# A change to a kernel

A Trainium2 kernel in Tile. Each change is traced through the code before it is run; then its result is given, and at the end why.

## The inputs

From the reference program:

~~~python
D_MODEL = 2048
BATCH = 1
SEQ = 256
DEPTH = 2
MEM_LEN = 256
HEAD_DIM = 128
MIX_W = D_MODEL
MEM_HEADS = 4
MEM_W = MEM_HEADS * HEAD_DIM
POOL_W = MIX_W - MEM_W
POOL_WINDOWS = (2, 4, 8, 16)
POOL_GROUPS = len(POOL_WINDOWS)
POOL_GC = POOL_W // POOL_GROUPS
NSA_W = MIX_W - MEM_W
NSA_HEADS = NSA_W // HEAD_DIM
NSA_KV_HEADS = 4
NSA_GROUP = NSA_HEADS // NSA_KV_HEADS
NSA_KV_W = NSA_KV_HEADS * HEAD_DIM
CMP_LEN = 32
CMP_STRIDE = 16
CMP_HID = 256
SEL_LEN = 64
SEL_TOPK = 16
WINDOW = 512
Q_CHUNK = 32
ROT_DIM = HEAD_DIM // 4
ROPE_THETA = 500000.0
NORM_EPS = 1e-6
FORCE_SCORE = 1e4
NEG_INF = -1e30
kernel_name = "yoco_pool_nsa_memory_hybrid"
_drawn_inputs = setup_inputs
def setup_inputs(seed: int = 0) -> dict:
    key = jax.random.key(seed)
    ks = jax.random.split(key, 20)
    n_a = DEPTH // 2
    n_b = DEPTH - n_a
    f32 = jnp.float32
    def w(k, shape, fan_in):
        return jax.random.normal(k, shape, f32) * (fan_in ** -0.5)
    def gain(k, shape):
        return 1.0 + 0.05 * jax.random.normal(k, shape, f32)
    x = jax.random.normal(ks[0], (BATCH, SEQ, D_MODEL), f32)
    mem = jax.random.normal(ks[1], (BATCH, MEM_LEN, D_MODEL), f32)
    offs = jax.random.randint(ks[2], (BATCH, 1), 0, 1024, dtype=jnp.int32)
    positions = (offs + jnp.arange(SEQ, dtype=jnp.int32)[None, :]).astype(jnp.int32)
    b_in_w = 2 * NSA_W + 3 * NSA_HEADS + 2 * MEM_W
    return {
        "x": x,
        "mem": mem,
        "positions": positions,
        "norm_g": gain(ks[3], (DEPTH, D_MODEL)),
        "mem_norm_g": gain(ks[4], (DEPTH, D_MODEL)),
        "w_mem_kv": w(ks[5], (DEPTH, D_MODEL, 2 * MEM_W), D_MODEL),
        "w_out": w(ks[6], (DEPTH, MIX_W, D_MODEL), MIX_W),
        "a_w_in": w(ks[7], (n_a, D_MODEL, 2 * POOL_W + 2 * MEM_W), D_MODEL),
        "a_w_pool": w(ks[8], (n_a, POOL_GROUPS, POOL_GC, POOL_GC), POOL_GC),
        "a_pool_scale": gain(ks[9], (n_a, POOL_W)),
        "b_w_in": w(ks[10], (n_b, D_MODEL, b_in_w), D_MODEL),
        "kv_norm_g": gain(ks[11], (D_MODEL,)),
        "w_kv": w(ks[12], (D_MODEL, 6 * NSA_KV_W), D_MODEL),
        "cmp_pe": 0.1 * jax.random.normal(ks[13], (2, CMP_LEN, HEAD_DIM), f32),
        "cmp_w1": w(ks[14], (2, CMP_LEN * HEAD_DIM, CMP_HID), CMP_LEN * HEAD_DIM),
        "cmp_w2": w(ks[15], (2, CMP_HID, HEAD_DIM), CMP_HID),
        "final_g": gain(ks[16], (D_MODEL,)),
    }
def setup_inputs(seed=0):
    import zlib
    import numpy as np
    out = dict(_drawn_inputs(seed))
    spreads = {}
    factors = {'mem_norm_g': 8.0, 'kv_norm_g': 8.0, 'cmp_pe': 4.576}
    for name, (base, spread) in spreads.items():
        noise = np.random.default_rng([zlib.crc32(name.encode()), seed]).standard_normal(out[name].shape)
        drawn = base * np.exp(spread * noise) if base else spread * noise
        out[name] = __import__('jax').numpy.asarray(drawn.astype(out[name].dtype))
    for name, factor in factors.items():
        out[name] = (out[name] * factor).astype(out[name].dtype)
    return out
~~~

## The kernel

This version passes the check below.

~~~python
import math
from collections import deque
import numpy as np
import concourse.bass as bass
import concourse.tile as tile
from concourse import mybir
from concourse._compat import with_exitstack
F32 = mybir.dt.float32
F32R = mybir.dt.float32r
BF16 = mybir.dt.bfloat16
I32 = mybir.dt.int32
AF = mybir.ActivationFunctionType
ALU = mybir.AluOpType
AX = mybir.AxisListType
PSUM = bass.MemoryType.PSUM
DRAM = bass.MemoryType.DRAM
P = 128
S = 256
D = 2048
KT = D // P
HD = 128
SCALE = HD ** -0.5
EPS = 1e-6
NEG = -2.0 ** 100
POOL_WINDOWS = (2, 4, 8, 16)
NCMP = 15
MAGIC = 12582912.0
C_BT = 0
BT_W = 144 + 128
C_M1 = C_BT + 4 * BT_W
C_MC = C_M1 + 256
C_RV = C_MC + 32
C_INV = C_RV + 2
C_N = C_INV + 16
def const_array():
    c = np.zeros((P, C_N), np.float32)
    t = np.arange(S)
    for gi, win in enumerate(POOL_WINDOWS):
        s_ = np.arange(S)[:, None]
        b = ((s_ <= t) & (s_ > t - win)) / np.minimum(t + 1, win) - (s_ == t)
        o = C_BT + gi * BT_W
        c[:, o:o + 144] = b[:128, :144]
        c[:, o + 144:o + BT_W] = b[128:, 128:]
    p = np.arange(P)[:, None]
    c[:, C_M1:C_M1 + 256] = np.where(np.arange(256)[None, :] <= p + 128, 0.0, NEG)
    n = np.arange(16)[None, :]
    for a in range(2):
        ok = (n < NCMP) & (16 * n + 31 <= p + 128 * a)
        c[:, C_MC + 16 * a:C_MC + 16 * a + 16] = np.where(ok, 0.0, NEG)
        c[:, C_RV + a] = (p[:, 0] + 128 * a) >= 31
    c[:, C_INV:C_INV + 16] = (500000.0 ** (-np.arange(16, dtype=np.float64) * 2.0 / 32)).astype(np.float32)[None, :]
    return c
def first_array(inputs):
    rows = [np.asarray(inputs[n]).reshape(-1, P) for n in ("mem_norm_g", "norm_g", "kv_norm_g", "a_pool_scale", "cmp_pe")]
    return np.ascontiguousarray(np.concatenate([np.eye(P, dtype=np.float32)] + [r.T for r in rows], axis=1))
@with_exitstack
def tile_trunk(ctx, tc, x, mem, xt, memt, positions, w_mem_kv, w_out, a_w_in, a_w_pool, b_w_in, w_kv, cmp_w1, cmp_w2,
               final_g, first, consts, out):
    nc = tc.nc
    V, A, G, T = nc.vector, nc.scalar, nc.gpsimd, nc.tensor
    def pool(name, bufs, **kw):
        return ctx.enter_context(tc.tile_pool(name=name, bufs=bufs, **kw))
    cp = pool("cp", 1)
    big = pool("big", 2)
    wr = pool("wr", 4)
    wsp = pool("wsp", 4)
    kvp = pool("kvp", 1)
    wk = pool("wk", 2)
    sm = pool("sm", 4)
    pj = pool("pj", 4, space=PSUM)
    ms = pool("ms", 3, space=PSUM)
    ot = pool("ot", 1, space=PSUM)
    dr = pool("dr", 1, space=DRAM)
    def f32(ap):
        return ap.bitcast(F32)
    bg = deque()
    def pump():
        while bg:
            try:
                return next(bg[0])
            except StopIteration:
                bg.popleft()
    def flush(upto=None):
        while bg and (upto is None or upto in bg):
            pump()
    def later(gen):
        bg.append(gen)
        return gen
    def natural():
        return wk.tile([P, 2, 512], F32, name="nat", tag="nat", bufs=3)
    def pst(name):
        return ms.tile([P, 512], F32, name=name, tag="ms")
    def qpair():
        return [wk.tile([P, S], F32R, name=f"q{i}", tag="q", bufs=6) for i in range(2)]
    def split_scaled(hi, lo, src, scale):
        A.activation(hi, src, AF.Copy, scale=scale)
        V.scalar_tensor_tensor(lo, src, scale, f32(hi), op0=ALU.mult, op1=ALU.subtract)
    def split(hi, lo, src):
        A.copy(hi, src)
        V.tensor_tensor(out=lo, in0=src, in1=f32(hi), op=ALU.subtract)
    def mm3(o, s, m, start, stop, **kw):
        T.matmul(o, s[0], m[1], start=start, stop=False, **kw)
        T.matmul(o, s[0], m[0], start=False, stop=False, **kw)
        T.matmul(o, s[1], m[0], start=False, stop=stop, **kw)
    def wload(src, gain=None, dst=None, parts=1):
        a, n = src.shape[1], src.shape[2]
        raw = wr.tile([P, 1024], F32, name="raw")[:, 0:a * n].rearrange("p (a n) -> p a n", n=n)
        for i in range(parts):
            i_ = slice(i * a // parts, (i + 1) * a // parts)
            nc.sync.dma_start(raw[:, i_, :], src[:, i_, :])
        wh, wl = dst or [wsp.tile([P, 1024], F32R, name=z)[:, 0:a * n].rearrange("p (a n) -> p a n", n=n)
                         for z in ("wh", "wl")]
        if gain is None:
            split(wh, wl, raw)
        else:
            for i in range(a):
                split_scaled(wh[:, i, :], wl[:, i, :], raw[:, i, :], gain[:, i:i + 1])
        return wh, wl
    def project(w, c0, nw, xs, gain=None, groups=None, pp=None, done=True, pre=None):
        wv = w.rearrange("(kt p) n -> p kt n", p=P)
        fresh = pp is None
        if fresh:
            pp = [pj.tile([P, 512], F32, name=f"pp{s}", tag="pp")[:, 0:nw] for s in range(2)]
        groups = list(range(KT // 2)) if groups is None else groups
        for i, kg in enumerate(groups):
            if pre:
                pre(kg)
            wt = wload(wv[:, 2 * kg:2 * kg + 2, c0:c0 + nw], gain[:, 2 * kg:2 * kg + 2] if gain is not None else None, parts=2 if pre and kg == 0 else 1)
            for a in range(2):
                k = 2 * kg + a
                first = fresh and i == 0 and a == 0
                last = done and i == len(groups) - 1 and a == 1
                for s in range(2):
                    r = slice(s * P, (s + 1) * P)
                    mm3(pp[s], [z[:, r] for z in xs[k]], [z[:, a, :] for z in wt], first, last)
            pump()
        return pp
    def rstd_of(ss, name):
        n = ss.shape[1]
        v = cp.tile([P, n], F32, name=name + "_v")
        V.reduce_sum(v, ss, axis=AX.X)
        V.tensor_scalar(v, v, 1.0 / D, EPS, op0=ALU.mult, op1=ALU.add)
        r = cp.tile([P, n], F32, name=name)
        G.tensor_tensor(out=r, in0=v, in1=mhalf.to_broadcast([P, n]), op=ALU.pow)
        return r
    def big_pair(name):
        h = big.tile([P, KT, S], F32R, name=name + "h", tag="bigh")
        l = big.tile([P, KT, S], F32R, name=name + "l", tag="bigl")
        return [(h[:, k, :], l[:, k, :]) for k in range(KT)]
    def square_sum(src, acc):
        jk = wk.tile([P, 512], BF16, name="sqj", tag="sqj", bufs=1)[:, 0:src.shape[1]]
        A.activation(jk, src, AF.Square, accum_out=acc)
    def two_T(nat, k0, dst, gain=None):
        ps = pst("psT").rearrange("p (a s) -> p a s", s=S)
        n = len(dst)
        for a in range(n):
            for t in range(2):
                T.transpose(ps[:, a, t * P:(t + 1) * P], nat[:, t, (k0 + a) * P:(k0 + a + 1) * P], ident)
        for a in range(n):
            if gain is None:
                split(*dst[a], ps[:, a, :])
            else:
                split_scaled(*dst[a], ps[:, a, :], gain[:, a:a + 1])
    def rows_scaled(pp, r, nw):
        nat = natural()
        for t in range(2):
            A.activation(nat[:, t, 0:nw], pp[t][:, 0:nw], AF.Copy, scale=r[:, t:t + 1])
        return nat
    def silu_gate(pp, r, nw):
        gn = natural()
        for t in range(2):
            A.activation(gn[:, t, 0:nw], pp[t], AF.Silu, scale=r[:, t:t + 1])
        return gn
    def values(pp, r, vv):
        for t in range(2):
            split_scaled(vv[0][:, t, :], vv[1][:, t, :], pp[t], r[:, t:t + 1])
    def keys_T(nat, hi, lo):
        for h0 in (0, 2):
            ps = pst("psH").rearrange("p (a s) -> p a s", s=S)
            for a in range(2):
                for t in range(2):
                    T.transpose(ps[:, a, t * P:(t + 1) * P], nat[:, t, (h0 + a) * P:(h0 + a + 1) * P], ident)
            split(hi[:, h0:h0 + 2], lo[:, h0:h0 + 2], ps.rearrange("p a (t m) -> p a t m", m=P))
            yield
    def q_T(nat, h):
        ps = pst("psQ")[:, 0:S]
        for t in range(2):
            T.transpose(ps[:, t * P:(t + 1) * P], nat[:, t, h * P:(h + 1) * P], ident)
        q = qpair()
        split(q[0], q[1], ps)
        return q
    def gate_T(gn, h):
        ps = pst("psG")[:, 0:S]
        for t in range(2):
            T.transpose(ps[:, t * P:(t + 1) * P], gn[:, t, h * P:(h + 1) * P], ident)
        gt = wk.tile([P, S], F32, name="gt", tag="gt", bufs=4)
        A.copy(gt, ps)
        return gt
    def gated_out(o, gt, yh, yl):
        y = wk.tile([P, S], F32, name="yf", tag="yf", bufs=2)
        V.tensor_tensor(out=y, in0=o, in1=gt, op=ALU.mult)
        A.copy(yh, y)
        G.tensor_tensor(out=yl, in0=y, in1=f32(yh), op=ALU.subtract)
    def mem_attention(qn, gn, kT, vv, ys):
        qs, gt, pms = {}, {}, {}
        def scores(h):
            sc = pst("scm").rearrange("p (t m) -> p t m", m=S)
            for t in range(2):
                r = slice(t * P, (t + 1) * P)
                mm3(sc[:, t, :], [z[:, r] for z in qs[h]], [z[:, h, :] for z in kT], True, True)
            mx = sm.tile([P, 2], F32, name="mmx")
            V.reduce_max(mx, sc, axis=AX.X)
            V.tensor_scalar(mx, mx, -SCALE, None, op0=ALU.mult)
            pm = wk.tile([P, 800], F32, name="pm", tag="pm", bufs=2)[:, 0:512].rearrange("p (t m) -> p t m", m=S)
            su = sm.tile([P, 2], F32, name="msu")
            for t in range(2):
                A.activation(pm[:, t, :], sc[:, t, :], AF.Exp, bias=mx[:, t:t + 1], scale=SCALE,
                             accum_out=su[:, t:t + 1])
            V.reciprocal(su, su)
            for t in range(2):
                V.tensor_scalar(pm[:, t, :], pm[:, t, :], su[:, t:t + 1], None, op0=ALU.mult)
            pms[h] = pm
        def transposed(h):
            ps = pst("ptm").rearrange("p (a s) -> p a s", s=S)
            for m in range(2):
                for t in range(2):
                    T.transpose(ps[:, m, t * P:(t + 1) * P], pms[h][:, t, m * P:(m + 1) * P], ident)
            pt = [wk.tile([P, 2, S], F32R, name=f"pA{i}", tag=f"pA{i}") for i in range(2)]
            split(*pt, ps)
            pms[h] = pt
        def outs(h):
            o = ot.tile([P, 512], F32, name="o_m", tag="ot")[:, 0:S]
            for m in range(2):
                mm3(o, [z[:, m, h * HD:(h + 1) * HD] for z in vv], [z[:, m, :] for z in pms[h]], m == 0, m == 1)
            gated_out(o, gt[h], *ys[h])
        qs[0] = q_T(qn, 0)
        yield
        for i in range(5):
            if i < 4:
                scores(i)
                yield
            if i + 1 < 4:
                qs[i + 1] = q_T(qn, i + 1)
            if i < 4:
                gt[i] = gate_T(gn, i)
                yield
            if i:
                transposed(i - 1)
                yield
                outs(i - 1)
                yield
    fst = cp.tile([P, 128 + 156], F32, name="fst")
    nc.scalar.dma_start(fst, first)
    ident, cols = fst[:, 0:128], fst[:, 128:]
    memg = [cols[:, 0:16], cols[:, 16:32]]
    ng = [cols[:, 32:48], cols[:, 48:64]]
    kvg = cols[:, 64:80]
    psc = cols[:, 80:92]
    pecol = [cols[:, 92:124], cols[:, 124:156]]
    cst = cp.tile([P, C_N], F32, name="cst")
    mask1 = cst[:, C_M1:C_M1 + 256]
    mask0 = cst[:, C_M1 + 128:C_M1 + 256]
    invf = cst[:, C_INV:C_INV + 16]
    mhalf = cp.tile([P, 1], F32, name="mhalf")
    G.memset(mhalf, -0.5)
    posi = cp.tile([P, 3], I32, name="posi")
    G.memset(posi, 0)
    wz = wk.tile([P, 512], BF16, name="wz", tag="sqj", bufs=1)
    V.memset(wz, 0.0)
    wo = ot.tile([P, 512], F32, name="wo", tag="ot")
    for i in range(11):
        T.matmul(wo, wz[:, 0:128], wz, start=i == 0, stop=i == 10)
    trig = cp.tile([P, 3, 2, 32], F32, name="trig")
    def rotary_tables():
        nc.sync.dma_start(cst, consts)
        nc.sync.dma_start(posi[:, 0:2], positions.rearrange("o (t p) -> p (o t)", p=P))
        for g in range(4):
            nc.sync.dma_start(posi[16 * g:16 * g + NCMP, 2:3],
                              positions[0, 31:31 + 16 * NCMP - 15:16].rearrange("(n o) -> n o", o=1))
        yield
        yield
        posf = cp.tile([P, 3], F32, name="posf")
        V.tensor_copy(posf, posi)
        ang = wk.tile([P, 48], F32, name="ang", tag="rp1", bufs=1)
        kk = wk.tile([P, 48], F32, name="kk", tag="rp2", bufs=1)
        for a in range(3):
            V.tensor_scalar(ang[:, 16 * a:16 * a + 16], invf, posf[:, a:a + 1], None, op0=ALU.mult)
        V.tensor_scalar(kk, ang, 1.0 / (2 * math.pi), MAGIC, op0=ALU.mult, op1=ALU.add)
        V.tensor_scalar(kk, kk, -MAGIC, None, op0=ALU.add)
        yield
        rem = 2 * math.pi
        for bits in (5, 14, 22, None):
            piece = rem if bits is None else math.floor(rem * 2 ** bits) / 2 ** bits
            rem -= piece
            V.scalar_tensor_tensor(ang, kk, -piece, ang, op0=ALU.mult, op1=ALU.add)
        V.tensor_scalar(ang, ang, 3.1415925, -3.1415925, op0=ALU.min, op1=ALU.max)
        yield
        angv = ang.rearrange("p (a j) -> p a j", j=16)
        sn = cp.tile([P, 3, 16], F32, name="sn")
        A.activation(sn, angv, AF.Sin)
        hs = cp.tile([P, 3, 16], F32, name="hs")
        A.activation(hs, angv, AF.Sin, scale=0.5)
        V.tensor_tensor(out=hs, in0=hs, in1=hs, op=ALU.mult)
        V.tensor_scalar(trig[:, :, 0, 0:16], hs, -2.0, 1.0, op0=ALU.mult, op1=ALU.add)
        V.tensor_scalar(trig[:, :, 0, 16:32], hs, -2.0, 1.0, op0=ALU.mult, op1=ALU.add)
        V.tensor_scalar(trig[:, :, 1, 0:16], sn, -1.0, None, op0=ALU.mult)
        V.tensor_copy(trig[:, :, 1, 16:32], sn)
        yield
    def rope(v, h, a0, na, np_=P):
        cb = trig[:np_, a0:a0 + na, 0, :].unsqueeze(2).to_broadcast([np_, na, h, 32])
        sl = trig[:np_, a0:a0 + na, 1, 0:16].unsqueeze(2).to_broadcast([np_, na, h, 16])
        sh = trig[:np_, a0:a0 + na, 1, 16:32].unsqueeze(2).to_broadcast([np_, na, h, 16])
        t1 = wk.tile([P, 2, 4, 32], F32, name="rp1", tag="rp1", bufs=1)[:np_, 0:na, 0:h, :]
        t2 = wk.tile([P, 2, 4, 32], F32, name="rp2", tag="rp2", bufs=1)[:np_, 0:na, 0:h, :]
        V.tensor_tensor(out=t1, in0=v[:, :, :, 0:32], in1=cb, op=ALU.mult)
        V.tensor_tensor(out=t2[:, :, :, 0:16], in0=v[:, :, :, 16:32], in1=sl, op=ALU.mult)
        V.tensor_tensor(out=t2[:, :, :, 16:32], in0=v[:, :, :, 0:16], in1=sh, op=ALU.mult)
        V.tensor_tensor(out=v[:, :, :, 0:32], in0=t1, in1=t2, op=ALU.add)
    def heads(nat, n):
        return nat[:, :, 0:n * HD].rearrange("p t (h d) -> p t h d", d=HD)
    memT = big_pair("mt")
    mv = mem[0].rearrange("(t p) d -> p t d", p=P)
    mss = cp.tile([P, 2, 4], F32, name="mss")
    def split_T(src, c, n, dst, gain=None):
        rt = natural().rearrange("p t n -> p (t n)")[:, 0:n * S].rearrange("p (k s) -> p k s", s=S)
        nc.sync.dma_start(rt, src[:, c:c + n, :])
        for i in range(n):
            if gain is None:
                split(*dst[c + i], rt[:, i, :])
            else:
                split_scaled(*dst[c + i], rt[:, i, :], gain[:, c + i:c + i + 1])
    def pre_mem(kg):
        split_T(memt, 2 * kg, 2, memT)
    def squares(src, acc):
        for c in range(4):
            xn = natural()
            nc.sync.dma_start(xn, src[:, :, c * 512:(c + 1) * 512])
            yield
            for t in range(2):
                square_sum(xn[:, t, :], acc[:, t, c:c + 1])
            yield
    kT0 = kvp.tile([P, 2, 4, S], F32R, name="ak", tag="ak")
    v0 = kvp.tile([P, 2, 2, 512], F32R, name="av", tag="av")
    kT0, v0 = [kT0[:, i] for i in range(2)], [v0[:, i] for i in range(2)]
    pp = project(w_mem_kv[0], 0, 512, memT, memg[0], pre=pre_mem)
    sq = later(squares(mv, mss))
    p1 = project(w_mem_kv[0], 512, 512, memT, memg[0])
    flush(sq)
    rm = rstd_of(mss, "rm")
    later(keys_T(rows_scaled(pp, rm, 512), *[z.rearrange("p h (t m) -> p h t m", m=P) for z in kT0]))
    x0 = big_pair("x0")
    xv = x[0].rearrange("(t p) d -> p t d", p=P)
    xss = cp.tile([P, 2, 4], F32, name="xss")
    def x_parts():
        for c in range(0, KT, 4):
            split_T(xt, c, 4, x0, ng[0])
            yield
    values(p1, rm, v0)
    later(rotary_tables())
    later(x_parts())
    later(squares(xv, xss))
    kT1 = kvp.tile([P, 2, 4, S], F32R, name="bk", tag="bk")
    v1 = kvp.tile([P, 2, 2, 512], F32R, name="bv", tag="bv")
    kT1, v1 = [kT1[:, i] for i in range(2)], [v1[:, i] for i in range(2)]
    pp = project(w_mem_kv[1], 0, 512, memT, memg[1])
    later(keys_T(rows_scaled(pp, rm, 512), *[z.rearrange("p h (t m) -> p h t m", m=P) for z in kT1]))
    pp = project(w_mem_kv[1], 512, 512, memT, memg[1])
    values(pp, rm, v1)
    flush()
    rx = rstd_of(xss, "rx")
    y0 = big_pair("y0")
    qn = rows_scaled(project(a_w_in[0], 3072, 512, x0), rx, 512)
    gn = silu_gate(project(a_w_in[0], 3584, 512, x0), rx, 512)
    later(mem_attention(qn, gn, kT0, v0, y0[12:]))
    def pooled(g, un, ds_, wps):
        bt = cst[:, C_BT + g * BT_W:C_BT + (g + 1) * BT_W]
        wpv = a_w_pool[0, g].rearrange("(a p) n -> p a n", p=P)
        for c in range(3):
            pool_, tags = (kvp, ("vc0", "vc1")) if c == 2 else (wk, ("pB0", "pB1"))
            dst = [pool_.tile([P, 512], F32R, name=f"wp{i}", tag=tags[i])[:, 0:384]
                   .rearrange("p (a n) -> p a n", n=384) for i in range(2)]
            wps.append(wload(wpv[:, c:c + 1, :], dst=dst))
            ps = pst("pool")[:, 0:S]
            c_ = slice(c * P, (c + 1) * P)
            T.matmul(ps[:, 0:144], un[:, 0, c_], bt[:, 0:144], start=True, stop=False, skip_group_check=True)
            T.matmul(ps[:, 128:256], un[:, 1, c_], bt[:, 144:272], start=False, stop=True, skip_group_check=True)
            d = qpair()
            split(d[0], d[1], ps)
            ds_.append(d)
            yield
    def mixed(g, sg, ds_, wps):
        for t in range(2):
            ps = pst("mix")[:, 0:384]
            r = slice(t * P, (t + 1) * P)
            for c in range(3):
                mm3(ps, [z[:, r] for z in ds_[c]], [z[:, 0, :] for z in wps[c]], c == 0, c == 2)
            V.tensor_tensor(out=sg[:, t, 0:384], in0=ps, in1=sg[:, t, 0:384], op=ALU.mult)
            yield
        for c0, n in ((0, 2), (2, 1)):
            k = 3 * g + c0
            two_T(sg, c0, y0[k:k + n], psc[:, k:k + n])
            yield
    for g in range(4):
        un = rows_scaled(project(a_w_in[0], 384 * g, 384, x0), rx, 384)
        if g == 0:
            flush()
        ds_, wps = [], []
        pl = later(pooled(g, un, ds_, wps))
        sg = silu_gate(project(a_w_in[0], 1536 + 384 * g, 384, x0), rx, 384)
        flush(pl)
        mx_ = later(mixed(g, sg, ds_, wps))
    h1d = dr.tile([S, D], F32, name="h1d")
    h1v = h1d.rearrange("(t p) d -> p t d", p=P)
    ov = out[0].rearrange("(t p) d -> p t d", p=P)
    h1 = big_pair("h1")
    ss1 = cp.tile([P, 2, 4], F32, name="ss1")
    def h1_T(xr, c):
        yield
        for j in range(2):
            k = 4 * c + 2 * j
            two_T(xr, 2 * j, h1[k:k + 2])
            yield
    for c in range(4):
        n_ = slice(c * 512, (c + 1) * 512)
        if c == 0:
            pp = project(w_out[0], 0, 512, y0, groups=[6, 7, 0, 1, 2, 3], done=False)
            flush()
            pp = project(w_out[0], 0, 512, y0, groups=[4, 5], pp=pp)
        else:
            pp = project(w_out[0], c * 512, 512, y0)
        xr = natural()
        nc.sync.dma_start(xr, xv[:, :, n_])
        for t in range(2):
            V.tensor_tensor(out=xr[:, t, :], in0=pp[t], in1=xr[:, t, :], op=ALU.add)
            square_sum(xr[:, t, :], ss1[:, t, c:c + 1])
        nc.gpsimd.dma_start(h1v[:, :, n_], xr)
        later(h1_T(xr, c))
    bw = b_w_in[0]
    pp = project(bw, 3108, 512, h1, ng[1], groups=[0, 1, 2, 3, 4, 5], done=False)
    flush()
    pp = project(bw, 3108, 512, h1, ng[1], groups=[6, 7], pp=pp)
    r1 = rstd_of(ss1, "r1")
    nr1 = cp.tile([P, 2], F32, name="nr1")
    V.tensor_scalar(nr1, r1, -1.0, None, op0=ALU.mult)
    y1 = big_pair("y1")
    qn = rows_scaled(pp, r1, 512)
    gn = silu_gate(project(bw, 3620, 512, h1, ng[1]), r1, 512)
    later(mem_attention(qn, gn, kT1, v1, y1[12:]))
    kcn = kvp.tile([64, 128], F32, name="kcn")
    vs = kvp.tile([P, 2, 2, 512], F32R, name="vs", tag="ak")
    vw = kvp.tile([P, 2, 2, 512], F32R, name="vw", tag="av")
    vs, vw = [vs[:, i] for i in range(2)], [vw[:, i] for i in range(2)]
    vc = [kvp.tile([P, 4, HD], F32R, name=f"vc{i}", tag=f"vc{i}") for i in range(2)]
    def compress(idx, nat):
        zs = [kvp.tile([P, 32, 4, 16], F32R, name=f"z{i}", tag=("bk", "bv")[i]) for i in range(2)]
        pe = pecol[idx]
        for g in range(4):
            z = wk.tile([P, 800], F32, name="z", tag="pm", bufs=2)[:, 0:512].rearrange("p (l n) -> p l n", n=16)
            ps = pst("psC")[:, 0:S]
            for t in range(2):
                T.transpose(ps[:, t * P:(t + 1) * P], nat[:, t, g * P:(g + 1) * P], ident)
            G.memset(z[:, 16:32, 15:16], 0.0)
            pv = ps.rearrange("p (n l) -> p l n", l=16)
            V.tensor_tensor(out=z[:, 0:16, :], in0=pv, in1=pe[:, 0:16].unsqueeze(2).to_broadcast([P, 16, 16]), op=ALU.add)
            V.tensor_tensor(out=z[:, 16:32, 0:15], in0=pv[:, :, 1:16],
                            in1=pe[:, 16:32].unsqueeze(2).to_broadcast([P, 16, 15]), op=ALU.add)
            split(zs[0][:, :, g, :], zs[1][:, :, g, :], z)
            yield
        yield
        w1 = cmp_w1[idx].rearrange("(l p) n -> p l n", p=P)
        hp = ot.tile([P, 512], F32, name="hp", tag="ot")[0:64, 0:256]
        for lg in range(8):
            wt = wload(w1[:, 4 * lg:4 * lg + 4, :])
            for a in range(4):
                l = 4 * lg + a
                mm3(hp, [z[:, l, :, :] for z in zs], [z[:, a, :] for z in wt], l == 0, l == 31)
            yield
        hn = wk.tile([64, 256], F32, name="hn", tag="pm", bufs=2)
        A.activation(hn, hp, AF.Silu)
        yield
        ps = pst("hT")[:, 0:128].rearrange("p (a n) -> p a n", n=64)
        for a in range(2):
            T.transpose(ps[:, a, :], hn[:, a * P:(a + 1) * P], ident[:64, :64])
        hh = [z[:, 0:128].rearrange("p (a n) -> p a n", n=64) for z in qpair()]
        split(*hh, ps)
        w2 = wload(cmp_w2[idx].rearrange("(a p) n -> p a n", p=P))
        yield
        if idx == 0:
            o = ot.tile([P, 512], F32, name="kco", tag="ot")[0:64, 0:128]
            for a in range(2):
                mm3(o, [z[:, a, :] for z in hh], [z[:, a, :] for z in w2], a == 0, a == 1)
            V.tensor_copy(kcn, o)
            rope(kcn.unsqueeze(1).unsqueeze(1), 1, 2, 1, 64)
        else:
            o = ot.tile([P, 512], F32, name="vco", tag="ot")[0:16, :].rearrange("p (g d) -> p g d", d=HD)
            for g in range(4):
                n_ = slice(16 * g, 16 * g + 16)
                for a in range(2):
                    mm3(o[:, g, :], [z[:, a, n_] for z in hh], [z[:, a, :] for z in w2], a == 0, a == 1)
            split(vc[0][0:16], vc[1][0:16], o)
        yield
    kcr = rows_scaled(project(w_kv, 0, 512, h1, kvg), r1, 512)
    pp = project(w_kv, 512, 512, h1, kvg)
    flush()
    later(compress(0, kcr))
    vcn = rows_scaled(pp, r1, 512)
    values(project(w_kv, 1536, 512, h1, kvg), r1, vs)
    later(compress(1, vcn))
    values(project(w_kv, 2560, 512, h1, kvg), r1, vw)
    ksn = rows_scaled(project(w_kv, 1024, 512, h1, kvg), r1, 512)
    rope(heads(ksn, 4), 4, 0, 2)
    flush()
    kn = [kvp.tile([P, 4, 528], F32R, name=f"kn{i}", tag=("bk", "bv")[i]) for i in range(2)]
    def cmp_keys():
        ps = pst("kcT")[:, 0:64]
        T.transpose(ps, kcn, ident[:64, :64])
        split(*[z[:, :, 0:16] for z in kn], ps.rearrange("p (g n) -> p g n", n=16))
        yield
    def keys_of(off):
        return [z[:, :, 16:528].rearrange("p g (t b m) -> p g t b m", b=2, m=128)[:, :, :, off, :] for z in kn]
    later(cmp_keys())
    later(keys_T(ksn, *keys_of(0)))
    kwn = rows_scaled(project(w_kv, 2048, 512, h1, kvg), r1, 512)
    rope(heads(kwn, 4), 4, 0, 2)
    later(keys_T(kwn, *keys_of(1)))
    gates = cp.tile([P, 2, 36], F32, name="gates")
    def nsa_heads():
        qs, gt, pms = {}, {}, {}
        def scores(g, h):
            q0, q1 = [z[:, 0:P] for z in qs[g, h]], [z[:, P:S] for z in qs[g, h]]
            pm = wk.tile([P, 800], F32, name="pm", tag="pm", bufs=2)
            s0, s1 = pst("sc0"), pst("sc1")
            mm3(s0[:, 0:272], q0, [z[:, g, 0:272] for z in kn], True, True)
            mm3(s0[:, 272:400], q1, [z[:, g, 400:528] for z in kn], True, True)
            mm3(s1[:, 0:400], q1, [z[:, g, 0:400] for z in kn], True, True)
            mx = sm.tile([P, 2, 3], F32, name="nmx")
            su = sm.tile([P, 2, 3], F32, name="nsu")
            half = sm.tile([P, 1], F32, name="half")
            low = -3.0e38
            def masked(o, n, src, mk, start, acc):
                dst = pm[:, o:o + n]
                if len(src.shape) == 3:
                    dst, mk = [z.rearrange("p (a m) -> p a m", m=128) for z in (dst, mk)]
                V.tensor_tensor_reduce(dst, src, mk, 1.0, start, ALU.add, ALU.max, acc)
            masked(0, 16, s0[:, 0:16], cst[:, C_MC:C_MC + 16], low, mx[:, 0, 0:1])
            masked(16, 128, s0[:, 16:144], mask0, low, mx[:, 0, 1:2])
            masked(144, 128, s0[:, 144:272], mask0, low, mx[:, 0, 2:3])
            masked(672, 128, s0[:, 272:400], mask0, low, half)
            masked(272, 16, s1[:, 0:16], cst[:, C_MC + 16:C_MC + 32], low, mx[:, 1, 0:1])
            masked(288, 256, s1[:, 16:400].rearrange("p (a m) -> p a m", m=128)[:, ::2, :], mask1, low, mx[:, 1, 1:2])
            masked(544, 128, s1[:, 144:272], mask1[:, 0:128], half, mx[:, 1, 2:3])
            segs = [(0, 16, 0, 0), (16, 128, 0, 1), (144, 128, 0, 2), (272, 16, 1, 0), (288, 256, 1, 1), (544, 256, 1, 2)]
            V.tensor_scalar(mx, mx, -SCALE, None, op0=ALU.mult)
            for o, n, t, b in segs:
                A.activation(pm[:, o:o + n], pm[:, o:o + n], AF.Exp, bias=mx[:, t, b:b + 1], scale=SCALE,
                             accum_out=su[:, t, b:b + 1])
            cf = sm.tile([P, 2, 3], F32, name="ncf")
            V.reciprocal(cf, su)
            hd = 3 * g + h
            V.tensor_tensor(out=cf, in0=cf, in1=gates[:, :, 3 * hd:3 * hd + 3], op=ALU.mult)
            for o, n, t, b in segs:
                V.tensor_scalar(pm[:, o:o + n], pm[:, o:o + n], cf[:, t, b:b + 1], None, op0=ALU.mult)
            pms[g, h] = pm
        def transposed(g, h):
            pm = pms[g, h]
            pa = pst("ptA").rearrange("p (a s) -> p a s", s=S)
            for a in range(2):
                T.transpose(pa[:, a, 0:P], pm[:, 16 + 128 * a:144 + 128 * a], ident)
                T.transpose(pa[:, a, P:S], pm[:, 288 + 256 * a:416 + 256 * a], ident)
            pA = [wk.tile([P, 2, S], F32R, name=f"pA{i}", tag=f"pA{i}") for i in range(2)]
            split(*pA, pa)
            pb = pst("ptB")
            for a in range(2):
                T.transpose(pb[:, a * P:(a + 1) * P], pm[:, 416 + 256 * a:544 + 256 * a], ident)
                T.transpose(pb[0:16, 256 + a * P:256 + (a + 1) * P], pm[:, 272 * a:272 * a + 16], ident)
            pB = [wk.tile([P, 512], F32R, name=f"pB{i}", tag=f"pB{i}") for i in range(2)]
            split(*[z[0:16, 256:512] for z in pB], pb[0:16, 256:512])
            split(*[z[:, 0:256] for z in pB], pb[:, 0:256])
            pms[g, h] = pA, pB
        def outs(g, h):
            pA, pB = pms.pop((g, h))
            hd = 3 * g + h
            o = ot.tile([P, 512], F32, name="o_n", tag="ot")[:, 0:S]
            d_ = slice(g * HD, (g + 1) * HD)
            kw = dict(skip_group_check=True)
            mm3(o, [z[:, 0, d_] for z in vs], [z[:, 0, :] for z in pA], True, False, **kw)
            mm3(o, [z[:, 0, d_] for z in vw], [z[:, 1, :] for z in pA], False, False, **kw)
            mm3(o[:, P:S], [z[:, 1, d_] for z in vs], [z[:, 0:128] for z in pB], False, False, **kw)
            mm3(o[:, P:S], [z[:, 1, d_] for z in vw], [z[:, 128:256] for z in pB], False, False, **kw)
            mm3(o, [z[0:16, g, :] for z in vc], [z[0:16, 256:512] for z in pB], False, True, **kw)
            gated_out(o, gt.pop((g, h)), *y1[hd])
        todo = [(g, h) for g in (3, 0, 1, 2) for h in range(3)]
        def ready(i, what):
            while i < len(todo) and todo[i][0] not in what:
                yield
        yield from ready(0, qns)
        qs[todo[0]] = q_T(qns[todo[0][0]], todo[0][1])
        yield
        for i in range(len(todo) + 1):
            last = i >= len(todo) - 3
            if i < len(todo):
                scores(*todo[i])
                yield
            if i + 1 < len(todo):
                yield from ready(i + 1, qns)
                qs[todo[i + 1]] = q_T(qns[todo[i + 1][0]], todo[i + 1][1])
            yield
            if i:
                j = i - 1
                transposed(*todo[j])
                if not last:
                    yield
                yield from ready(j, gns)
                gt[todo[j]] = gate_T(gns[todo[j][0]], todo[j][1])
                yield
                outs(*todo[j])
                done.append(todo[j])
                yield
    qns, gns, done = {}, {}, []
    def project_q(g):
        pq = project(bw, 384 * g, 420 if g == 3 else 384, h1, ng[1])
        if g == 3:
            for t in range(2):
                A.activation(gates[:, t, :], pq[t][:, 384:420], AF.Exp, scale=nr1[:, t:t + 1])
            V.tensor_scalar(gates, gates, 1.0, None, op0=ALU.add)
            V.reciprocal(gates, gates)
            for t in range(2):
                gc = gates[:, t, :].rearrange("p (h b) -> p h b", b=3)[:, :, 0]
                V.tensor_scalar(gc, gc, cst[:, C_RV + t:C_RV + t + 1], None, op0=ALU.mult)
        qn = rows_scaled(pq, r1, 384)
        rope(heads(qn, 3), 3, 0, 2)
        qns[g] = qn
    def project_gate(g):
        gns[g] = silu_gate(project(bw, 1572 + 384 * g, 384, h1, ng[1]), r1, 384)
    for g in (3, 0, 1, 2):
        project_q(g)
        if g == 3:
            later(nsa_heads())
        project_gate(g)
    fgv = final_g.rearrange("(o n) -> o n", o=1)
    ss2 = cp.tile([P, 2, 5], F32, name="ss2")
    hg = [kvp.tile([P, D], F32, name=f"hg{t}", tag=("ak", "av")[t]) for t in range(2)]
    early, mid = [6, 7, 5, 0], [1, 2]
    def heads_done(n):
        while len(done) < n:
            pump()
    def residual(n_):
        xr = natural()
        nc.sync.dma_start(xr[:, :, 0:n_.stop - n_.start], h1v[:, :, n_])
        fgb = wk.tile([P, 512], F32, name="fgb", tag="pm", bufs=2)[:, 0:n_.stop - n_.start]
        nc.sync.dma_start(fgb, fgv[:, n_].to_broadcast([P, n_.stop - n_.start]))
        return xr, fgb
    def finish(pp_, xr, fgb, n_, t, part):
        w_ = n_.stop - n_.start
        V.tensor_tensor(out=xr[:, t, 0:w_], in0=pp_, in1=xr[:, t, 0:w_], op=ALU.add)
        square_sum(xr[:, t, 0:w_], ss2[:, t, part:part + 1])
        V.tensor_tensor(out=hg[t][:, n_], in0=xr[:, t, 0:w_], in1=fgb, op=ALU.mult)
    def store(t):
        r2 = cp.tile([P, 1], F32, name=f"r2_{t}")
        V.tensor_scalar(r2, ss2[:, t, 4:5], 1.0 / D, part[:, t:t + 1], op0=ALU.mult, op1=ALU.add)
        G.tensor_tensor(out=r2, in0=r2, in1=mhalf, op=ALU.pow)
        for i, (o, n) in enumerate(((0, 384), (1408, 256), (384, 512), (1664, 384), (896, 512))):
            z = hg[t][:, o:o + n]
            if i % 2:
                A.activation(z, z, AF.Copy, scale=r2)
            else:
                V.tensor_scalar(z, z, r2, None, op0=ALU.mult)
            (nc.scalar if i % 2 else nc.sync).dma_start(ov[:, t, o:o + n], z)
    cn = [slice(512 * c, 512 * c + 512) for c in range(3)] + [slice(1536, 1792), slice(1792, 2048)]
    heads_done(6)
    p0 = project(w_out[1], 0, 512, y1, groups=early, done=False)
    p1 = project(w_out[1], 512, 512, y1, groups=early, done=False)
    heads_done(9)
    p0 = project(w_out[1], 0, 512, y1, groups=mid, pp=p0, done=False)
    p1 = project(w_out[1], 512, 512, y1, groups=mid, pp=p1, done=False)
    heads_done(11)
    p0 = project(w_out[1], 0, 512, y1, groups=[3], pp=p0, done=False)
    p1 = project(w_out[1], 512, 512, y1, groups=[3], pp=p1, done=False)
    flush()
    p0 = project(w_out[1], 0, 512, y1, groups=[4], pp=p0)
    z0 = residual(cn[0])
    for t in range(2):
        finish(p0[t], *z0, cn[0], t, 0)
    p1 = project(w_out[1], 512, 512, y1, groups=[4], pp=p1)
    z1 = residual(cn[1])
    for t in range(2):
        finish(p1[t], *z1, cn[1], t, 1)
    lw = [big.tile([P, KT, 256], F32R, name=f"lw{i}", tag=("bigh", "bigl")[i]) for i in range(2)]
    wv = w_out[1].rearrange("(kt p) n -> p kt n", p=P)
    def last_weights():
        for kq in range(4):
            k_ = slice(4 * kq, 4 * kq + 4)
            wload(wv[:, k_, cn[4]], dst=[z[:, k_, :] for z in lw])
            yield
            yield
    later(last_weights())
    p2 = project(w_out[1], 1024, 512, y1)
    z2 = residual(cn[2])
    for t in range(2):
        finish(p2[t], *z2, cn[2], t, 2)
    p3 = project(w_out[1], 1536, 256, y1)
    z3, z4 = residual(cn[3]), None
    flush()
    for t in range(2):
        finish(p3[t], *z3, cn[3], t, 3)
    z4 = residual(cn[4])
    part = cp.tile([P, 2], F32, name="part")
    V.reduce_sum(part, ss2[:, :, 0:4], axis=AX.X)
    V.tensor_scalar(part, part, 1.0 / D, EPS, op0=ALU.mult, op1=ALU.add)
    for t in range(2):
        p4 = pj.tile([P, 512], F32, name="p4", tag="pp")[:, 0:256]
        r = slice(t * P, (t + 1) * P)
        for k in range(KT):
            mm3(p4, [z[:, r] for z in y1[k]], [z[:, k, :] for z in lw], k == 0, k == KT - 1)
        finish(p4, *z4, cn[4], t, 4)
        store(t)
_INS = ['x', 'mem', 'positions', 'w_mem_kv', 'w_out', 'a_w_in', 'a_w_pool', 'b_w_in', 'w_kv', 'cmp_w1', 'cmp_w2',
        'final_g']
_OUTS = [((1, 256, 2048), 'float32')]
def kernel(**inputs):
    import concourse.bacc as _bacc
    from concourse.bass_utils import run_bass_kernel_spmd as _run
    nc = _bacc.Bacc("TRN2", target_bir_lowering=False, num_devices=1)
    arrays, args = {}, []
    arrs = [(n, np.ascontiguousarray(inputs[n])) for n in _INS]
    for n in ("x", "mem"):
        arrs.append((n + "t", np.ascontiguousarray(inputs[n][0].T.reshape(KT, P, S).transpose(1, 0, 2))))
    arrs = arrs[:2] + arrs[-2:] + arrs[2:-2]
    arrs += [("first", first_array(inputs)), ("consts", const_array())]
    for name, a in arrs:
        arrays[f"in_{name}_dram"] = a
        args.append(nc.dram_tensor(f"in_{name}_dram", a.shape, mybir.dt.from_np(a.dtype), kind="ExternalInput").ap())
    for i, (shape, dtype) in enumerate(_OUTS):
        dt = mybir.dt.from_np(np.dtype(dtype))
        args.append(nc.dram_tensor(f"out_{i}_dram", shape, dt, kind="ExternalOutput").ap())
    with tile.TileContext(nc, schedule_with_timeline_sim=True) as tc:
        tile_trunk(tc, *args)
    r = _run(nc, [arrays], core_ids=[0])
    got = tuple(r.results[0][f"out_{i}_dram"] for i in range(len(_OUTS)))
    return got[0]
~~~

## The check

Each version is built for the chip and then run in the instruction-level simulator with its race detector on. The run must end, and the outputs must be finite and agree with the reference within bounds. A version can fail by a data race, a semaphore race, a deadlock, NaN or inf, wrong values, a read of memory that it has not written, or a refusal by the build. The simulator fills memory that was never written with NaN and refuses most reads of bytes that still belong to an earlier tile. Tile gives a tile its slot at its first write; tiles of one tag take their slots in the order in which the code first writes them, while other ready work may be reordered; a deadlock over slots is found when the kernel is built.

## Change 1, to the kernel above

~~~diff
--- before.py
+++ after.py
@@ -91,7 +91,7 @@
     def pst(name):
         return ms.tile([P, 512], F32, name=name, tag="ms")
     def qpair():
-        return [wk.tile([P, S], F32R, name=f"q{i}", tag="q", bufs=6) for i in range(2)]
+        return [wk.tile([P, S], F32R, name=f"q{i}", tag="q", bufs=4) for i in range(2)]
     def split_scaled(hi, lo, src, scale):
         A.activation(hi, src, AF.Copy, scale=scale)
         V.scalar_tensor_tensor(lo, src, scale, f32(hi), op0=ALU.mult, op1=ALU.subtract)
@@ -146,6 +146,8 @@
     def big_pair(name):
         h = big.tile([P, KT, S], F32R, name=name + "h", tag="bigh")
         l = big.tile([P, KT, S], F32R, name=name + "l", tag="bigl")
+        return by_rows(h, l)
+    def by_rows(h, l):
         return [(h[:, k, :], l[:, k, :]) for k in range(KT)]
     def square_sum(src, acc):
         jk = wk.tile([P, 512], BF16, name="sqj", tag="sqj", bufs=1)[:, 0:src.shape[1]]
@@ -197,7 +199,7 @@
         A.copy(gt, ps)
         return gt
     def gated_out(o, gt, yh, yl):
-        y = wk.tile([P, S], F32, name="yf", tag="yf", bufs=2)
+        y = wk.tile([P, S], F32, name="yf", tag="yf", bufs=1)[:, 0:o.shape[1]]
         V.tensor_tensor(out=y, in0=o, in1=gt, op=ALU.mult)
         A.copy(yh, y)
         G.tensor_tensor(out=yl, in0=y, in1=f32(yh), op=ALU.subtract)
@@ -376,9 +378,13 @@
         bt = cst[:, C_BT + g * BT_W:C_BT + (g + 1) * BT_W]
         wpv = a_w_pool[0, g].rearrange("(a p) n -> p a n", p=P)
         for c in range(3):
-            pool_, tags = (kvp, ("vc0", "vc1")) if c == 2 else (wk, ("pB0", "pB1"))
-            dst = [pool_.tile([P, 512], F32R, name=f"wp{i}", tag=tags[i])[:, 0:384]
-                   .rearrange("p (a n) -> p a n", n=384) for i in range(2)]
+            if c == 0:
+                wp = wk.tile([P, 1536], F32R, name="wp", tag="late", bufs=1)
+            if c < 2:
+                dst = [wp[:, 768 * c + 384 * i:768 * c + 384 * i + 384] for i in range(2)]
+            else:
+                dst = [kvp.tile([P, 512], F32R, name=f"wp{i}", tag=f"vc{i}")[:, 0:384] for i in range(2)]
+            dst = [z.rearrange("p (a n) -> p a n", n=384) for z in dst]
             wps.append(wload(wpv[:, c:c + 1, :], dst=dst))
             ps = pst("pool")[:, 0:S]
             c_ = slice(c * P, (c + 1) * P)
@@ -442,7 +448,8 @@
     r1 = rstd_of(ss1, "r1")
     nr1 = cp.tile([P, 2], F32, name="nr1")
     V.tensor_scalar(nr1, r1, -1.0, None, op0=ALU.mult)
-    y1 = big_pair("y1")
+    y1hl = [big.tile([P, KT, S], F32R, name=f"y1{z}", tag="big" + z) for z in "hl"]
+    y1 = by_rows(*y1hl)
     qn = rows_scaled(pp, r1, 512)
     gn = silu_gate(project(bw, 3620, 512, h1, ng[1]), r1, 512)
     later(mem_attention(qn, gn, kT1, v1, y1[12:]))
@@ -525,7 +532,7 @@
     later(keys_T(kwn, *keys_of(1)))
     gates = cp.tile([P, 2, 36], F32, name="gates")
     def nsa_heads():
-        qs, gt, pms = {}, {}, {}
+        qs, gt, pms, late, part = {}, {}, {}, {}, {}
         def scores(g, h):
             q0, q1 = [z[:, 0:P] for z in qs[g, h]], [z[:, P:S] for z in qs[g, h]]
             pm = wk.tile([P, 800], F32, name="pm", tag="pm", bufs=2)
@@ -573,22 +580,50 @@
             for a in range(2):
                 T.transpose(pb[:, a * P:(a + 1) * P], pm[:, 416 + 256 * a:544 + 256 * a], ident)
                 T.transpose(pb[0:16, 256 + a * P:256 + (a + 1) * P], pm[:, 272 * a:272 * a + 16], ident)
-            pB = [wk.tile([P, 512], F32R, name=f"pB{i}", tag=f"pB{i}") for i in range(2)]
-            split(*[z[0:16, 256:512] for z in pB], pb[0:16, 256:512])
-            split(*[z[:, 0:256] for z in pB], pb[:, 0:256])
-            pms[g, h] = pA, pB
+            pc = wk.tile([P, 2, S], F32R, name="pc", tag="pc", bufs=1)
+            pc = [pc[0:16, i, :] for i in range(2)]
+            split(*pc, pb[0:16, 256:512])
+            if h == 0:
+                late[g] = wk.tile([P, 1536], F32R, name="late", tag="late", bufs=1)
+                if g != 2:
+                    part[g] = wk.tile([P, 3, P], F32, name="part", tag="part", bufs=1)
+            split(*[second(g, z)[:, :, h, :] for z in range(2)], pb[:, 0:256].rearrange("p (a s) -> p a s", s=P))
+            pms[g, h] = pA, pc
         def outs(g, h):
-            pA, pB = pms.pop((g, h))
+            pA, pc = pms.pop((g, h))
             hd = 3 * g + h
             o = ot.tile([P, 512], F32, name="o_n", tag="ot")[:, 0:S]
             d_ = slice(g * HD, (g + 1) * HD)
             kw = dict(skip_group_check=True)
             mm3(o, [z[:, 0, d_] for z in vs], [z[:, 0, :] for z in pA], True, False, **kw)
             mm3(o, [z[:, 0, d_] for z in vw], [z[:, 1, :] for z in pA], False, False, **kw)
-            mm3(o[:, P:S], [z[:, 1, d_] for z in vs], [z[:, 0:128] for z in pB], False, False, **kw)
-            mm3(o[:, P:S], [z[:, 1, d_] for z in vw], [z[:, 128:256] for z in pB], False, False, **kw)
-            mm3(o, [z[0:16, g, :] for z in vc], [z[0:16, 256:512] for z in pB], False, True, **kw)
-            gated_out(o, gt.pop((g, h)), *y1[hd])
+            if g == 2:
+                for a, z_ in enumerate((vs, vw)):
+                    mm3(o[:, P:S], [z[:, 1, d_] for z in z_], [second(g, z)[:, a, h, :] for z in range(2)],
+                        False, False, **kw)
+            mm3(o, [z[0:16, g, :] for z in vc], pc, False, True, **kw)
+            if g == 2:
+                gated_out(o, gt.pop((g, h)), *y1[hd])
+                done.append(hd)
+                return
+            gated_out(o[:, 0:P], gt[g, h][:, 0:P], *[z[:, 0:P] for z in y1[hd]])
+            A.copy(part[g][:, h, :], o[:, P:S])
+        def outs_late(g):
+            d_ = slice(g * HD, (g + 1) * HD)
+            o = ot.tile([P, 512], F32, name="o_l", tag="ot")[:, 0:384]
+            pb = [second(g, z).rearrange("p a h s -> p a (h s)") for z in range(2)]
+            mm3(o, [z[:, 1, d_] for z in vs], [z[:, 0, :] for z in pb], True, False)
+            mm3(o, [z[:, 1, d_] for z in vw], [z[:, 1, :] for z in pb], False, True)
+            y = part[g]
+            V.tensor_tensor(out=y, in0=y, in1=o.rearrange("p (h s) -> p h s", s=P), op=ALU.add)
+            for h in range(3):
+                V.tensor_tensor(out=y[:, h, :], in0=y[:, h, :], in1=gt.pop((g, h))[:, P:S], op=ALU.mult)
+            yh, yl = [z[:, 3 * g:3 * g + 3, P:S] for z in y1hl]
+            A.copy(yh, y)
+            G.tensor_tensor(out=yl, in0=y, in1=f32(yh), op=ALU.subtract)
+            done.extend(range(3 * g, 3 * g + 3))
+        def second(g, z):
+            return late[g][:, 768 * z:768 * z + 768].rearrange("p (a h s) -> p a h s", a=2, s=P)
         todo = [(g, h) for g in (3, 0, 1, 2) for h in range(3)]
         def ready(i, what):
             while i < len(todo) and todo[i][0] not in what:
@@ -614,7 +649,8 @@
                 gt[todo[j]] = gate_T(gns[todo[j][0]], todo[j][1])
                 yield
                 outs(*todo[j])
-                done.append(todo[j])
+                if todo[j][0] != 2 and todo[j][1] == 2:
+                    outs_late(todo[j][0])
                 yield
     qns, gns, done = {}, {}, []
     def project_q(g):
~~~

### Trace

1. Hunks in order.
- `qpair`: tag "q" in wk, 6 slots to 4.
- `big_pair` returns through a new `by_rows(h, l)`; same list.
- `gated_out`: "yf" 2 slots to 1, sliced to `o.shape[1]`.
- `pooled`: weights for c = 0, 1 move from "pB0"/"pB1" into one `wp` [P,1536], tag "late", one slot; c = 2 keeps vc0/vc1.
- `y1hl` names the two y1 tiles.
- `nsa_heads`: new dicts `late`, `part`; `transposed` writes `pc` (tag "pc") and `second(g, z)`; `outs` defers the second query half of groups 3, 0, 1; new `outs_late`; `done` now gets head numbers.

2. Space. Removed from wk: pB0 and pB1, two slots of 2 KiB each, 8192 bytes; two q slots, 2048; one yf slot, 1024. Added: late 6144, pc 2048, part 1536. That is 9728 against 11264, so wk shrinks by 1536 bytes per partition. PSUM pools are untouched.

3. Four q slots against `pooled`. Each group calls `d = qpair()` three times, six tiles, and `ds_` keeps all until `mixed`. Slots 1 to 4 go to d0 and d1. The split into d2 must wait for the release of d0. Last readers of d0 are in `mixed`, t = 1, c = 0, and these are written after t = 0, c = 2, which reads d2. In strict written order that is a cycle: d2 waits for t1c0, which follows t0c2, which waits for d2.

4. Does anything force that written order? Matmul t1c0 reads d0, `wps[0]`, and a new "mix" PSUM tile; it has no data edge from t0c2, which writes the other "mix" tile. Scheduling takes ready work, so the three matmuls of t1c0 may be placed ahead of t0c2, provided a PSUM slot is free. Tag "ms" has three slots. First writes run pool c0, pool c1, pool c2, mix t0, mix t1. The c0 and c1 tiles are released once split into d0 and d1. Held then: pool c2 (its split is waiting), mix t0 (opened by t0c0), and one free slot for mix t1. So t0c0, t0c1, t1c0 and t1c1 all run, d0 and d1 are released, d2 gets its slots, then t0c2 and t1c2 finish.

5. Order constraints on the side. The mix t1 tile is first written after mix t0, as the code says. Two accumulation groups are open at once, but in different PSUM tiles, hence different banks; the Trainium skill (PSUM page) limits a `first_mm` clear to the bank of its output. The `two_T` tiles come after mix t1 and can take the slot of pool c2. Weights `wps[2]` sit in vc0/vc1, whose earlier readers are the previous group's `mixed`. So the cycle is avoidable, though only by reordering. A builder that held PE to written order would deadlock here; the printed lines do not show that restriction.

6. Group to group for q. d0 of g+1 needs slots that `mixed(g)` releases, and `mixed(g)` precedes `pooled(g+1)` in `bg`. For g = 0 the `flush()` has already finished `mem_attention`. Elsewhere, mem and NSA heads hold one pair in use and one ahead, four tiles; compress takes one pair at a time.

7. `wp`. At c = 0: columns 0:384 and 384:768; at c = 1: 768:1152 and 1152:1536; disjoint, and reshaped to [P,1,384] as `wload` expects. `wp` survives the yields as a generator local. wp of g+1 is first written after the written reads of `mixed(g)`. Those reads do not depend on wp of g+1, so the one slot turns over. The last one, g = 3, is read long before `late[3]`.

8. `transposed`, trip (3,0). `late[3]` and `part[3]` are created; `second(3, z)` views 768 columns as a = 2, h = 3, s = 128. Writing `[:, :, 0, :]` takes [P,2,128] from `pb[:, 0:256]`, a = 0 the selected block, a = 1 the window block. These match the old pairing of 0:128 with vs and 128:256 with vw. `pc` is written on rows 0:16 and read only there, K = 16 against `vc[0:16]`. `second` is defined before the generator's first yield, so the name exists.

9. `outs(3,0)`. The first mm3 starts the whole 256 columns, then vw, then vc with stop. Columns 0:128 are complete for the first query half. Columns 128:256 lack only the second-key-block terms. `gated_out` takes [P,128] operands throughout. `A.copy(part[g][:, h, :], o[:, P:S])` saves the remainder. For g = 2 the deferred terms are issued before the vc stop as before.

10. `outs_late(3)`, after (3,2). The moving operand is [P,384], contiguous since h and s adjoin; output is 1536 bytes, inside one bank. All three h slices of `late[3]` were written by transposed (3,0), (3,1), (3,2). `part + o`, then each head times `gt[:, P:S]`, then stored through `y1hl[z][:, 9:12, P:S]`: the same rows and columns the heads own. V has one PSUM input, G has none, and all operands start at partition 0. The sum is linear before gating, so values agree.

11. One-slot tags across groups. `late[0]` is first written in transposed(0,0), the trip after `outs_late(3)`; `part[0]` is first written in `outs(0,0)`, later still. Tag "gt" has four slots; three live until `outs_late`, and the next `gate_T` comes after that. "pc" and "yf" are read before the next write in code, with no backward wait. "ot", one slot: `o` is read by V and A before `o_l` begins, and none of those reads needs `o_l`.

12. `done`. After groups 3 and 0 it holds 9, 10, 11, 0, 1, 2: length 6, and `early` reads k = 12 to 15, 10, 11, 0, 1. At length 9 come heads 3 to 5, with `mid` reading 2 to 5. At 11 come 6 and 7, for group [3]. `flush()` then gives 8 before [4] reads 8 and 9. Each read follows its writer. The `part` local to `nsa_heads` does not touch the later `part` that `store` reads.

13. Weighing. Values, shapes and the deferred halves hold. The riskiest access is the third `qpair()` in `pooled`: four slots for six live tiles. What closes it is `for t in range(2)` with its own `ps = pst("mix")` per t, plus the third "ms" slot, which let t1c0 and t1c1 go first. The forecast is a pass, with a slot deadlock at build as the remaining risk.

Verdict before the run: it passes the check (chance of passing: 66 in 100).

### Result

The version passed the check.

## Why change 1 passed

A near version deadlocked:

~~~text
DeadlockException: Deadlock detected!
Tile late3_6099 (needed by I-6100, InstTensorCopy from kernel.py::99) is waiting for a slot of tag 'ak' of pool 'kvp' (bufs=1); all of that tag's slots are held by vs_4009.
Tile o_n_6488 (needed by I-6489, InstMatmult from kernel.py::102) is waiting for a slot of tag 'ot' of pool 'ot' (bufs=1); all of that tag's slots are held by o_n_6192.
Tile psG_6648 (needed by I-6649, InstMatmult from kernel.py::197) is waiting for a slot of tag 'ms' of pool 'ms' (bufs=3); all of that tag's slots are held by ptB_6090, ptB_6432, ptB_6617.
[cut]
~~~

From that version to this one (the hunks that bear on the fault; 5 others are left out):

~~~diff
--- before.py
+++ after.py
@@ -92,5 +92,5 @@
         return ms.tile([P, 512], F32, name=name, tag="ms")
     def qpair():
-        return [wk.tile([P, S], F32R, name=f"q{i}", tag="q", bufs=6) for i in range(2)]
+        return [wk.tile([P, S], F32R, name=f"q{i}", tag="q", bufs=4) for i in range(2)]
     def split_scaled(hi, lo, src, scale):
         A.activation(hi, src, AF.Copy, scale=scale)
@@ -379,7 +379,11 @@
         wpv = a_w_pool[0, g].rearrange("(a p) n -> p a n", p=P)
         for c in range(3):
-            pool_, tags = (kvp, ("vc0", "vc1")) if c == 2 else (wk, ("pB0", "pB1"))
-            dst = [pool_.tile([P, 512], F32R, name=f"wp{i}", tag=tags[i])[:, 0:384]
-                   .rearrange("p (a n) -> p a n", n=384) for i in range(2)]
+            if c == 0:
+                wp = wk.tile([P, 1536], F32R, name="wp", tag="late", bufs=1)
+            if c < 2:
+                dst = [wp[:, 768 * c + 384 * i:768 * c + 384 * i + 384] for i in range(2)]
+            else:
+                dst = [kvp.tile([P, 512], F32R, name=f"wp{i}", tag=f"vc{i}")[:, 0:384] for i in range(2)]
+            dst = [z.rearrange("p (a n) -> p a n", n=384) for z in dst]
             wps.append(wload(wpv[:, c:c + 1, :], dst=dst))
             ps = pst("pool")[:, 0:S]
@@ -577,15 +581,15 @@
                 T.transpose(pb[:, a * P:(a + 1) * P], pm[:, 416 + 256 * a:544 + 256 * a], ident)
                 T.transpose(pb[0:16, 256 + a * P:256 + (a + 1) * P], pm[:, 272 * a:272 * a + 16], ident)
-            pB = [wk.tile([P, 512], F32R, name=f"pB{i}", tag=f"pB{i}") for i in range(2)]
-            split(*[z[0:16, 256:512] for z in pB], pb[0:16, 256:512])
-            if g in batched:
-                if h == 0:
-                    late[g] = kvp.tile([P, 2048], F32R, name=f"late{g}", tag=batched[g])
-                split(*[second(g, z)[:, :, h, :] for z in range(2)], pb[:, 0:256].rearrange("p (a s) -> p a s", s=P))
-            else:
-                split(*[z[:, 0:256] for z in pB], pb[:, 0:256])
-            pms[g, h] = pA, pB
+            pc = wk.tile([P, 2, S], F32R, name="pc", tag="pc", bufs=1)
+            pc = [pc[0:16, i, :] for i in range(2)]
+            split(*pc, pb[0:16, 256:512])
+            if h == 0:
+                late[g] = wk.tile([P, 1536], F32R, name="late", tag="late", bufs=1)
+                if g != 2:
+                    part[g] = wk.tile([P, 3, P], F32, name="part", tag="part", bufs=1)
+            split(*[second(g, z)[:, :, h, :] for z in range(2)], pb[:, 0:256].rearrange("p (a s) -> p a s", s=P))
+            pms[g, h] = pA, pc
         def outs(g, h):
-            pA, pB = pms.pop((g, h))
+            pA, pc = pms.pop((g, h))
             hd = 3 * g + h
             o = ot.tile([P, 512], F32, name="o_n", tag="ot")[:, 0:S]
@@ -618,9 +623,6 @@
             G.tensor_tensor(out=yl, in0=y, in1=f32(yh), op=ALU.subtract)
             done.extend(range(3 * g, 3 * g + 3))
-        batched = {3: "ak", 0: "av", 1: "ak"}
         def second(g, z):
             return late[g][:, 768 * z:768 * z + 768].rearrange("p (a h s) -> p a h s", a=2, s=P)
-        def first_part(g):
-            return f32(late[g][:, 1536:1920]).rearrange("p (h s) -> p h s", s=P)
         todo = [(g, h) for g in (3, 0, 1, 2) for h in range(3)]
         def ready(i, what):
~~~

The easiest place to break is the slot of `late[g]`. It is written in `transposed` and read in `outs_late`, or for g = 2 in `outs`; both also read `vs` and `vw`. The passing line is `late[g] = wk.tile([P, 1536], F32R, name="late", tag="late", bufs=1)`. That slot's earlier owner is `wp`, whose last reads are in `mixed`. Each later `late` tile waits for the previous group's `outs_late`, and none of these reads needs the new tile.

The near version wrote `tag=batched[g]` with `batched = {3: "ak", 0: "av", 1: "ak"}` in `kvp`, which has one buffer. The message says `late3_6099` waits for 'ak', held by `vs_4009`. `vs` cannot be released: `outs_late(3)` still reads it, together with `late[3]`, and so do the later `outs`. That is a closed cycle, taken from the code and the message. The waits of `o_n_6488` and `psG_6648` are likely consequences: `ptB_6090` likely waits for the copy into `late3_6099`.

The other squeeze is four "q" slots for the six tiles that `pooled` makes. It holds because `mixed` opens a separate `pst("mix")` for each t, so t = 1 can read d0 and d1 before d2 exists. The near version kept `bufs=6` there, so its run tests nothing about this.

On a chip. No chip run of this version is shown, and a pass in the simulator leaves that open.

The trace in hindsight. The forecast was right. Steps 7 and 11 decided it: the "late" slot passes from `wp` to each `late[g]` with no backward wait, which is what the near version lacked. One word in step 4 is false: matmul t1c0 writes its "mix" PSUM tile and does not read it, which leaves the argument as it was. Recounted: 8192 + 2048 + 1024 = 11264 bytes freed against 6144 + 2048 + 1536 = 9728 added, a fall of 1536; `done` reaches 6, 9 and 11 as step 12 says. The doubt left open in steps 5 and 13, whether PE work in `mixed` may be placed out of written order, was a reading of builder behaviour; the build's success settles it for this code. The trace did not set the new tag against "ak" and "av", where `vs` and `vw` live, in words.

To carry over. When a new tile takes a one-buffer tag, list the current holder's remaining uses and check that each of them can run without the new tile. When a tag loses slots, check that the readers holding the old tiles can run without the tile that waits.
